# A change to a kernel

A Trainium2 kernel in raw Bass. Each change is traced through the code before it is run; then its result is given, and at the end why.

## The inputs

From the reference program:

~~~python
D_MODEL = 1024
BATCH = 1
SEQ = 256
DEPTH = 2
CHUNK = 64
N_BRANCH = 3
POOL_GROUPS = 4
POOL_GW = 128
POOL_W = POOL_GROUPS * POOL_GW
POOL_WINDOWS = (2, 4, 8, 16)
ML_HEADS = 4
ML_DH = 128
ML_W = ML_HEADS * ML_DH
CONV_W = 4
FOX_HEADS = 8
FOX_DH = 64
FOX_W = FOX_HEADS * FOX_DH
Q_BLOCK = 128
D_FF = 2816
N_EXPERTS = 8
TOP_K = 2
D_FF_EXPERT = 3584
MOE_BLOCK = 128
NORM_EPS = 1e-6
IN_SIZES = (POOL_W, ML_W, ML_W, ML_W, ML_W, ML_HEADS, ML_HEADS, FOX_W, FOX_W, FOX_W, FOX_HEADS, N_BRANCH * D_MODEL)
IN_W = sum(IN_SIZES)
N_DENSE = (DEPTH + 1) // 2
N_MOE = DEPTH // 2
DEPTH_2 = 1
HEAD_DIM = 64
RWKV_HEADS = 6
RWKV_W = RWKV_HEADS * HEAD_DIM
D_DECAY_LORA = 64
D_AAA_LORA = 64
D_GATE_LORA = 128
RWKV_SPLITS = (RWKV_W, RWKV_W, RWKV_W, D_DECAY_LORA, D_AAA_LORA, D_GATE_LORA)
RWKV_COLS = sum(RWKV_SPLITS)
GN_EPS = 64e-5
NSA_Q_HEADS = 6
NSA_KV_GROUPS = 2
NSA_Q_PER_KV = NSA_Q_HEADS // NSA_KV_GROUPS
NSA_W = NSA_Q_HEADS * HEAD_DIM
NSA_N_BRANCH = 3
CMP_LEN = 32
def setup_inputs(seed=0):
    out = dict(first_inputs(seed))
    for name, value in second_inputs(seed + 1).items():
        if name != "x":
            out[name + "_2"] = value
    return out
def setup_inputs(seed=0):
    import zlib
    import numpy as np
    out = dict(_drawn_inputs(seed))
    spreads = {}
    factors = {'ml_b_i': 64.0,
     'post_mix_norm_2': 3.577,
     'pre_ffn_norm_2': 3.566,
     'post_ffn_norm_2': 18.462,
     'rw_k_k_2': 27.071,
     'rw_k_a_2': 4.239,
     'rw_gn_w_2': 4.492,
     'rw_gn_b_2': 5.612,
     'cmp_pe_k_2': 64.0,
     'cmp_pe_v_2': 8.0,
     's5_lam_re_2': 64.0,
     's5_lam_im_2': 26.096,
     's5_log_dt_2': 27.136,
     's5_b_re_2': 37.088,
     's5_b_im_2': 36.808,
     's5_c_re_2': 35.6,
     's5_c_im_2': 36.2,
     'conv_b_2': 3.63,
     'ple_norm_2': 35.787}
    for name, (base, spread) in spreads.items():
        noise = np.random.default_rng([zlib.crc32(name.encode()), seed]).standard_normal(out[name].shape)
        drawn = base * np.exp(spread * noise) if base else spread * noise
        out[name] = __import__('jax').numpy.asarray(drawn.astype(out[name].dtype))
    for name, factor in factors.items():
        out[name] = (out[name] * factor).astype(out[name].dtype)
    return out
~~~

## The kernel

This version passes the check below. Parts that the changes do not touch are left out, as marked.

~~~python
from contextlib import ExitStack
import numpy as np
import concourse.bass as bass
from concourse import mybir
F32 = mybir.dt.float32
I32 = mybir.dt.int32
ALU = mybir.AluOpType
ACT = mybir.ActivationFunctionType
AX = mybir.AxisListType
P = 128
T = 256
TT = T // P
D = 1024
# ... lines 14 to 21 left out
FOX_HEADS, FOX_DH = 8, 64
# ... lines 23 to 25 left out
N_EXPERTS, D_FFE = 8, 3584
RW_HEADS, HD, RW_W = 6, 64, 384
# ... lines 28 to 38 left out
        self.sem, self.n = sem, 0
    def on(self, ins, by=1):
        ins.then_inc(self.sem, by)
        self.n += by
        return ins
# ... lines 44 to 46 left out
    def step(self, ins, signal=None):
# ... lines 48 to 52 left out
class Machine:
# ... lines 54 to 57 left out
        sem = lambda name: ctx.enter_context(nc.semaphore(name))
# ... lines 59 to 75 left out
        self.bank = [ctx.enter_context(nc.psum_tensor(f"bank{i}", [P, 512], F32)) for i in range(8)]
# ... lines 77 to 111 left out
        _, kt, n = self.plan[i]
# ... lines 113 to 131 left out
    def mm(self, pe, out, lhsT, rhs, start, stop, signal=None, **kw):
        ins = pe.matmul(out, lhsT, rhs, start=start, stop=stop, **kw)
        if signal is not None:
            signal.on(ins)
        elif self.owed:
            ins.then_inc(self.slabs_used, self.owed)
            self.used += self.owed
            self.owed = 0
        return ins
    def settle(self, pe, signal):
        pe.wait_ge(signal.sem, signal.n)
        if self.owed:
            pe.sem_inc(self.slabs_used, self.owed)
            self.used += self.owed
            self.owed = 0
# ... lines 147 to 149 left out
FOX_FIRST = (("gate", "br"),) * 8
# ... lines 151 to 230 left out
    m.xT = m.sb("xT", [P, KD, T])
    m.hT = m.sb("hT", [P, KD, T])
    m.ident = m.sb("ident", [P, P])
# ... lines 234 to 242 left out
    m.quarter = m.sb("quarter", [P, T])
# ... lines 244 to 375 left out
def par(m, name, at=0, j=0, n=1):
    t, r = m.at[(name, at)]
    return m.param[:, t, r + j:r + j + n]
def rmsnorm(m, src, dst, name, l=0, tmp=None, add_to=None, tiles=KD, width=D, extra=None):
    nc = m.nc
    with ExitStack() as ctx:
# ... lines 382 to 384 left out
        with nc.Block() as block:
            @block.scalar
            def _(act):
                act.activation(sq[:], src, ACT.Square).then_inc(sq_ready.sem, 1)
                act.wait_ge(sum_ready.sem, 1)
                act.activation(rstd[:], m.bank[7][:, 0:T // 4], ACT.Sqrt, scale=1.0 / width, bias=m.eps[:, 0:1]).then_inc(root_ready.sem, 1)
            @block.tensor
            def _(pe):
                pe.wait_ge(sq_ready.sem, 1)
                for k in range(tiles):
                    for j in range(4):
                        m.mm(pe, m.bank[7][32 * j:32 * j + 32, 0:T // 4], m.ones[:, 0:32], sq[:, k, 64 * j:64 * j + 64], k == 0,
# ... lines 397 to 400 left out
            def _(v):
# ... lines 402 to 404 left out
                k_.step(v.tensor_tensor(wide[:].rearrange("p (j n) -> p j n", j=4), m.quarter[:].rearrange("p (j n) -> p j n", j=4),
                                        rstd[:].rearrange("p (j n) -> p j n", j=1).broadcast_to([P, 4, T // 4]), ALU.mult), wide_ready)
                v.wait_ge(spread.sem, 1)
                for k in range(tiles):
                    to = dst[:, k, :] if add_to is None else sq[:, k, :]
                    ins = v.scalar_tensor_tensor(out=to, in0=src[:, k, :], scalar=par(m, name, l, k), in1=m.bank[6][:, 0:T],
# ... lines 411 to 415 left out
                extra(m, block)
            @block.sync
# ... lines 418 to 423 stand in the diff
    for k in range(tiles):
        for j in range(4):
            m.mm(pe, m.bank[7][32 * j:32 * j + 32, 0:T // 4], m.ones[:, 0:32], sq[:, k, 64 * j:64 * j + 64], k == 0,
                 k == tiles - 1, signal if k == tiles - 1 and j == 3 else None)
def widen(m, v, wide, rstd):
    four = lambda x: x.rearrange("p (j n) -> p j n", j=4)
    return v.tensor_tensor(four(wide), four(m.quarter[:]), rstd.rearrange("p (j n) -> p j n", j=1)
                           .broadcast_to([P, 4, T // 4]), ALU.mult)
def projections(m, jobs, evacuate, vector_extra=None, extra=None):
# ... lines 433 to 438 left out
    with nc.Block() as block:
        @block.tensor
        def _(pe):
            for i, (j, q, key, rhs, kt, outs, last) in enumerate(pairs):
# ... lines 443 to 445 left out
                for h, (c, n) in enumerate(outs):
                    for k in range(kt):
                        end = h == len(outs) - 1 and k == kt - 1
                        m.mm(pe, m.bank[i % 4][0:n, h * T:(h + 1) * T], w[:, k, c:c + n], rhs[:, k, :],
# ... lines 450 to 452 left out
            m.settle(pe, pair_ready)
# ... lines 454 to 466 left out
def first_projections(m, l, jobs, put, small_loads):
    nc = m.nc
    pairs = [(key, q, last) for key in jobs for q, last in ((0, False), (2, True))]
    with ExitStack() as ctx:
        xg = m.kept[:]
        rstd, wide = m.sb("norm_rstd", [P, T // 4], ctx=ctx), m.sb("norm_wide", [P, T], ctx=ctx)
        r = m.sb("norm_r", [P, T], ctx=ctx)
        sq_ready, xg_ready, sum_ready, root_ready, wide_ready, spread, r_ready, pair_ready, pair_out, vchain = m.signals(10)
# ... lines 475 to 480 stand in the diff
                        pe.wait_ge(pair_out.sem, i - 3)
                    for h in range(2):
                        for k in range(KD):
                            if l == 0 and i == 0 and h == 0:
                                pe.wait_ge(xg_ready.sem, k + 1)
                            m.mm(pe, m.bank[i % 4][:, h * T:(h + 1) * T], w[:, k, (q + h) * P:(q + h + 1) * P], xg[:, k, :],
# ... lines 487 to 496 left out
                m.settle(pe, pair_ready)
            @block.scalar
            def _(act):
                for h in range(0 if l else 2):
                    act.activation(m.hT[:, 4 * h:4 * h + 4, :], m.xT[:, 4 * h:4 * h + 4, :], ACT.Square).then_inc(sq_ready.sem, 1)
                act.wait_ge(sum_ready.sem, 1)
                act.activation(rstd[:], m.bank[7][:, 0:T // 4], ACT.Sqrt, scale=1.0 / D, bias=m.eps[:, 0:1]).then_inc(root_ready.sem, 1)
# ... lines 504 to 506 left out
            def _(v):
                k_ = Engine(v, vchain.sem)
                for k in range(0 if l else KD):
                    v.tensor_scalar(xg[:, k, :], m.xT[:, k, :], par(m, "mix_norm_g", l, k), None, ALU.mult).then_inc(xg_ready.sem, 1)
# ... lines 511 to 531 left out
def token_major(m, jobs):
    nc = m.nc
    ready, out = m.signals(2)
    with nc.Block() as block:
        @block.tensor
        def _(pe):
            i = 0
            for key, dst, c0, n in jobs:
                w = m.slab(pe, key)
                for t in range(TT):
                    if i >= 4:
                        pe.wait_ge(out.sem, i - 3)
                    for k in range(KD):
                        m.mm(pe, m.bank[i % 4][:, 0:n], m.hT[:, k, t * P:(t + 1) * P], w[:, k, c0:c0 + n], k == 0,
# ... lines 546 to 563 left out
class Filler:
# ... lines 565 to 571 left out
    def make(self, pe):
        m, i = self.m, self.made - self.made0
        kind, n = self.units[self.made]
        bank = m.bank[6 + i % 2]
        if i >= 2:
            pe.wait_ge(self.out.sem, i - 1)
        if kind == "fxv":
            w = m.slab(pe, (self.l, "fxv"))
            for k in range(KD):
                m.mm(pe, bank[:], m.hT[:, k, n * P:(n + 1) * P], w[:, k, :], k == 0, k == KD - 1,
                     self.ready if k == KD - 1 else None)
            last = n == 1
        elif kind == "br":
            b, h, c = n // 8, n // 4 % 2, n % 4
            w = m.slab(pe, (self.l, "br", b, h))
            for k in range(4):
                m.mm(pe, bank[:, 0:T], w[:, k, c * P:(c + 1) * P], self.ys[b][:, k, :], k == 0, k == 3,
                     self.ready if k == 3 else None)
            last = c == 3
        else:
            c = n % 4
            w = m.slab(pe, (self.l, "fxk") if kind == "fxk" else (self.l, "gate", n // 4 % 3, n // 12))
            for k in range(KD):
                m.mm(pe, bank[:, 0:T], w[:, k, c * P:(c + 1) * P], m.hT[:, k, :], k == 0, k == KD - 1,
                     self.ready if k == KD - 1 else None)
            last = c == 3
        if last:
            m.done_with_slab()
        self.made += 1
# ... lines 601 to 603 left out
        bank = self.m.bank[6 + i % 2]
# ... lines 605 to 629 left out
        fill = Filler(m, l, fk, fv, logits, (y_pool, y_ml), br)
# ... lines 631 to 665 left out
def local_mixers(m, l, u, cs, dT, wgrp, wsm, y_pool, raw, qk, mv, mo, fq, gi, gf, ff):
    nc = m.nc
    with ExitStack() as ctx:
# ... lines 669 to 675 left out
        with nc.Block() as block:
# ... lines 677 to 709 left out
            def _(act):
# ... lines 711 to 717 left out
                act.activation(ex[0:4, 0, :], ab[0:4, 0, :], ACT.Exp, scale=-1.0).then_inc(exp_ready.sem, 1)
                act.activation(ex[0:8, 1, :], ab[0:8, 1, :], ACT.Exp, scale=-1.0).then_inc(exp_ready.sem, 1)
# ... lines 720 to 728 left out
                for i in range(2):
                    act.wait_ge(pair_ready.sem, i + 3)
                    act.activation(fq[:, 2 * i:2 * i + 2, :], m.bank[(7, 0)[i]][:].rearrange("p (c n) -> p c n", c=2), ACT.Copy,
                                   scale=FOX_DH ** -0.5)
# ... lines 733 to 790 left out
def mlstm(m, l, ctx, qk, mv, mo, gi, gf, y_ml, fill):
# ... lines 792 to 805 left out
    with nc.Block() as block:
# ... lines 807 to 851 left out
        def _(act):
            def weights(i):
                b = i % 2
                act.wait_ge(e_ready.sem, i + 1)
                act.activation(floor[:, b, :], m.bank[0 + b][:, T:2 * T], ACT.Exp, scale=-1.0).then_inc(floor_ready.sem, 1)
# ... lines 857 to 863 left out
            for i in range(ML_HEADS):
# ... lines 865 to 869 left out
                act.activation(sq[:, b, :], h[:, b, :], ACT.Square).then_inc(sq_ready.sem, 1)
# ... lines 871 to 881 left out
        def _(pe):
# ... lines 883 to 888 left out
            def scores(i):
                b = i % 2
                if i >= 2:
                    pe.wait_ge(head_out.sem, i - 1)
                pe.matmul(m.bank[0 + b][:, 0:T], m.onehot[0:4, i, :], M[:], start=True, stop=True)
                pe.matmul(m.bank[0 + b][:, T:2 * T], m.onehot[0:4, i, :], FM[:], start=True, stop=True).then_inc(bc_ready.sem, 1)
                pe.matmul(m.bank[2 + b][:, 0:T], qk[:, 4 + i, 0:P], qk[:, i, :], start=True, stop=True)
                pe.matmul(m.bank[2 + b][:, T:384], qk[:, 4 + i, P:T], qk[:, i, P:T], start=True, stop=True).then_inc(qk_ready.sem, 1)
            scores(0)
            scores(1)
            fill.make(pe)
            for i in range(ML_HEADS):
# ... lines 901 to 907 left out
                fill.make(pe)
                fill.make(pe)
                pe.wait_ge(sq_ready.sem, i + 1)
                pe.matmul(m.bank[b][:, 0:T], m.ones[:], sq[:, b, :], start=True, stop=True).then_inc(ms_ready.sem, 1)
                fill.make(pe)
                if i + 1 < ML_HEADS:
                    fill.make(pe)
                if i + 2 < ML_HEADS:
                    scores(i + 2)
# ... lines 917 to 920 left out
def attention(m, name, ctx, heads, put, fill=None, early=None):
    nc = m.nc
    n = len(heads)
    S = m.sb(f"S_{name}", [P, 2, 384], ctx=ctx)
# ... lines 925 to 928 left out
    sc_ready, vchain, s_ready, max_ready, x_ready, p_ready, pt_ready, pt_out, o_ready, o_out = m.signals(10)
    if fill:
        fill.start()
    if early:
        early.start()
    share = [len(FOX_FIRST[i] + FOX_SECOND[i]) for i in range(FOX_HEADS)]
    with nc.Block() as block:
        @block.tensor
        def _(pe):
            def scores(i):
                q, k = heads[i]["q"], heads[i]["k"]
                b, hp, kp = i % 2, heads[i]["half"] * 64, heads[i]["kw"] * 64
                assert hp == kp
                if i >= 2:
                    pe.wait_ge(s_ready.sem, i - 1)
                row = heads[i].get("row")
                for t, (c, s) in enumerate(((0, P), (P, T))):
                    ins = pe.matmul(m.bank[b][:, c:c + s], q[0][hp:hp + 64, q[1], t * P:(t + 1) * P],
                                    k[0][kp:kp + 64, k[1], 0:s], start=True, stop=row is None)
                    if row is not None:
                        ins = pe.matmul(m.bank[b][:, c:c + s], row[0], row[1][:, 0:s], start=False, stop=True)
                ins.then_inc(sc_ready.sem, 1)
            for _ in FOX_LEAD if fill else ():
                fill.make(pe)
# ... lines 953 to 962 stand in the diff
                pe.transpose(m.bank[2 + b][:, 0:P], X[:, b, 0:P], m.ident[:])
                pe.transpose(m.bank[2 + b][:, P:T], X[:, b, P:T], m.ident[:])
                pe.transpose(m.bank[2 + b][:, T:384], X[:, b, T:384], m.ident[:]).then_inc(pt_ready.sem, 1)
                for _ in FOX_SECOND[i] if fill else ():
                    fill.make(pe)
# ... lines 968 to 970 left out
                if i >= 4 and i % 2 == 0:
                    pe.wait_ge(o_out.sem, i // 2 - 1)
# ... lines 973 to 978 stand in the diff
            def soften(i):
                b = i % 2
                v.wait_ge(sc_ready.sem, i + 1)
# ... lines 982 to 988 left out
            for i in range(n):
# ... lines 990 to 1000 left out
                if early and i == n - 1:
                    early.gated(v, k, slice(2, 4))
# ... lines 1003 to 1005 left out
        if early:
            @block.gpsimd
            def _(g):
                early.weigh(g)
        @block.scalar
        def _(act):
# ... lines 1012 to 1024 left out
            for j in range(share[n - 1] if fill else 0):
                fill.move(act)
                if early and j < 3:
                    early.gate(act, j)
# ... lines 1029 to 1067 left out
def merge(m, l, ctx, y_fox, gates, br, router):
# ... lines 1069 to 1071 left out
    added, sq_done, xg_done, sums_ready, part_out, tok_ready, root_ready, turned = m.signals(8)
    part_sums = m.sb(f"part_sums_{l}", [P, T], ctx=ctx) if router else None
    with m.nc.Block() as block:
        @block.tensor
        def _(pe):
# ... lines 1077 to 1114 left out
            else:
                sums(3)
                pe.wait_ge(added.sem, 2)
# ... lines 1118 to 1127 left out
        def _(act):
# ... lines 1129 to 1133 left out
            for q in range(4):
                act.wait_ge(added.sem, q + 1)
                act.activation(squares[:, 2 * q:2 * q + 2, :], m.xT[:, 2 * q:2 * q + 2, :], ACT.Square).then_inc(sq_done.sem, 1)
            if router:
                act.wait_ge(tok_ready.sem, 1)
                act.activation(router.r, m.bank[1][:, 0:32].rearrange("p (t n) -> p t n", t=TT)[:, :, N_EXPERTS], ACT.Sqrt,
                               scale=1.0 / D, bias=m.eps[:, 0:1]).then_inc(root_ready.sem, 1)
# ... lines 1141 to 1145 left out
        def _(v):
# ... lines 1147 to 1163 left out
            for q in range(4):
                v.wait_ge(pair_ready.sem, q + 1)
                ins = v.tensor_tensor(m.xT[:, 2 * q:2 * q + 2, :], m.xT[:, 2 * q:2 * q + 2, :],
                                      m.bank[4 + q][:].rearrange("p (c n) -> p c n", c=2), ALU.add)
                k.step(ins, added)
                for c in (2 * q, 2 * q + 1):
                    to = m.hT if router else m.kept
                    v.tensor_scalar(to[:, c, :], m.xT[:, c, :], par(m, "ffn_norm_g", l, c), None, ALU.mult)\
                        .then_inc(xg_done.sem, 1)
            if router:
# ... lines 1174 to 1177 left out
                for t in range(TT):
                    ins = v.scalar_tensor_tensor(out=router.lg[:, t, :], in0=m.bank[1][:, 16 * t:16 * t + N_EXPERTS],
# ... lines 1180 to 1182 left out
        def _(sp):
            if router:
                sp.dma_start(router.w[:, :, 0:N_EXPERTS], m.a["moe_w_router"][0].rearrange("(k p) e -> p k e", p=P))\
# ... lines 1186 to 1189 left out
def embed(m, pe, i, bank, signal=None):
    w = m.slab(pe, ("2", "ple"))
    for h in range(2):
        for k in range(PLE // P):
            m.mm(pe, m.bank[bank][:, h * T:(h + 1) * T], w[:, k, (2 * i + h) * P:(2 * i + h + 1) * P], m.ple_T[:, k, :],
                 k == 0, k == PLE // P - 1, signal if h == 1 and k == PLE // P - 1 else None)
def gated_ffn(m, name, norm, l, keys, act_tile, act_tile_v, tail, extra_bufs, post=None, extra=None):
# ... lines 1197 to 1200 left out
    with ExitStack() as ctx:
# ... lines 1202 to 1210 left out
        with nc.Block() as block:
            @block.tensor
            def _(pe):
                slab = lambda which, f: m.slab(pe, (keys[which], f // 4 * 512))
                def down(f):
                    pe.wait_ge(act_ready.sem, f + 1)
                    w = slab(2, f)
                    for c in range(KD):
                        signal = down_done if c == KD - 1 else tail_ready if f == nf - 1 and c % 2 else None
                        m.mm(pe, m.bank[4 + c // 2][:, (c % 2) * T:(c % 2 + 1) * T], w[:, f % 4, c * P:(c + 1) * P],
                             act[:, f % 4, :], f == 0 and c % 2 == 0, f == nf - 1, signal, skip_group_check=True)
# ... lines 1222 to 1229 stand in the diff
                    if f == RAW_BLOCKS:
                        pe.wait_ge(h_ready.sem, KD)
                    for h in range(2):
                        w = slab(h, f)
                        for k in range(KD):
                            if post and f == 0 and h == 0:
                                pe.wait_ge(xg_ready.sem, k + 1)
                            m.mm(pe, m.bank[f % 4][:, h * T:(h + 1) * T], w[:, k, (f % 4) * P:(f % 4 + 1) * P],
# ... lines 1238 to 1248 left out
                    if post and f == nf - 1:
                        pe.wait_ge(act_ready.sem, nf - 2)
                        pe.wait_ge(m.load_in[4], 16)
                        for k in range(PLE // P):
                            for t in range(TT):
                                ins = pe.transpose(m.bank[3][:, k * T + t * P:k * T + (t + 1) * P],
                                                   m.ple_in[:, t, k * P:(k + 1) * P], m.ident[:])
# ... lines 1256 to 1259 left out
                if post:
                    pe.wait_ge(p_in.sem, 1)
                    embed(m, pe, 0, 2)
                    for q in range(4):
                        pe.wait_ge(last_sq.sem, q + 1)
                        for c in (2 * q, 2 * q + 1):
                            for j in range(4):
                                m.mm(pe, m.bank[0][32 * j:32 * j + 32, 0:T // 4], m.ones[:, 0:32], xg[:, c, 64 * j:64 * j + 64],
# ... lines 1268 to 1274 left out
                m.settle(pe, down_done)
            @block.scalar
            def _(act_e):
                k = Engine(act_e, achain.sem)
                root = lambda n: act_e.activation(rstd[:], m.bank[7][:, 0:T // 4], ACT.Sqrt, scale=1.0 / D,
# ... lines 1280 to 1282 left out
                for c in range(KD if post else 0):
                    act_e.wait_ge(x_ready.sem, c // 2 + 1)
                    act_e.activation(xg[:, c, :], m.xT[:, c, :], ACT.Copy, scale=par(m, norm, l, c)).then_inc(xg_ready.sem, 1)
                    act_e.activation(m.hT[:, c, :], m.xT[:, c, :], ACT.Square).then_inc(sq_ready.sem, 1)
# ... lines 1287 to 1292 left out
                for q in range(0 if post else 4):
                    act_e.wait_ge(h_out.sem, q + 1)
                    act_e.activation(m.hT[:, 2 * q:2 * q + 2, :], m.xT[:, 2 * q:2 * q + 2, :], ACT.Square)
# ... lines 1296 to 1450 left out
        self.selT = sb("selT", [P, GRP, T])
# ... lines 1452 to 1455 left out
        self.ye = sb("ye", [P, GRP, T])
# ... lines 1457 to 1461 left out
class Prepared:
# ... lines 1463 to 1536 left out
    def vector(self, v, part):
# ... lines 1538 to 1541 left out
        if part == 0:
            v.tensor_copy(LR, par(m, "s5_lam_re_2", 0, 0, NT))
            k.step(v.tensor_copy(LI, par(m, "s5_lam_im_2", 0, 0, NT)))
# ... lines 1545 to 1591 left out
class Routes:
    def __init__(self, m, x, ctx):
# ... lines 1594 to 1598 left out
        self.diag = x.selT[:, 0:TT, 0:P]
    def start(self):
        self.vchain, self.gchain, self.consts, self.mask_ready, self.pos_ready, self.e_ready, self.top_ready, self.h_out, \
            self.first_sel, self.diag_ready, self.rb_ready, self.rb_out = self.m.signals(12)
# ... lines 1603 to 1609 stand in the diff
    w_in, some_ready, pair_ready, sig_ready, hid_ready, down_done, step_added, steps_ready = m.signals(8)
    index_ready, token_ready, pchain = m.signals(3)
    picked, brought = (Signal(x) for x in m.fetch)
# ... lines 1613 to 1621 left out
    with nc.Block() as block:
        @block.tensor
        def _(pe):
            def locate(e):
                pe.wait_ge(token_ready.sem, 1)
                pe.wait_ge(sel_ready.sem, e)
                for t in range(TT):
                    m.mm(pe, m.bank[4][:, 0:CAP], x.token[:, t, :], x.sel[:, t, :], t == 0, t == TT - 1,
                         gath if t == TT - 1 else None)
            def gather(e):
                for g in range(GRP):
                    for t in range(TT):
                        for cg in range(4):
                            end = g == GRP - 1 and t == TT - 1 and cg == 3
                            m.mm(pe, m.bank[4 + g // 2][32 * cg:32 * cg + 32, (g % 2) * T:(g % 2 + 1) * T],
                                 x.sel[:, t, 32 * g:32 * g + 32], x.h_tok[:, t, cg * T:(cg + 1) * T], t == 0 and g % 2 == 0,
                                 t == TT - 1, gath if end else None, skip_group_check=True)
            def expand(key, e, w, banks, ready, q0=0, q1=KD // 2):
                nb = waves(e)[w][1]
                for q in range(q0, q1):
                    s = m.slab(pe, (key, e, w, q))
                    for kk in range(2):
                        k = 2 * q + kk
                        for g in range(GRP):
                            for cg in range(4):
                                end = k == KD - 1 and g == GRP - 1 and cg == 3
                                m.mm(pe, banks[g][32 * cg:32 * cg + 32, 0:32 * nb], x.he[:, e % 2, g, k, :],
                                     chunk(s[:, kk, :], cg, nb), k == 0, k == KD - 1, ready if end else None,
                                     skip_group_check=True)
                    m.done_with_slab()
            def contract(e, w):
                nb = waves(e)[w][1]
                for b in range(nb):
                    s = m.slab(pe, ("ed", e, w, b // 4))
                    for g in range(GRP):
                        for cg in range(4):
                            first, last = w == 0 and b == 0, w == 1 and b == nb - 1
                            end = last and g == GRP - 1 and cg == 3
                            m.mm(pe, DN[g // 2][32 * cg:32 * cg + 32, (g % 2) * T:(g % 2 + 1) * T], x.actT[w][:, g, b, :],
                                 s[:, b % 4, cg * T:(cg + 1) * T], first and g % 2 == 0, last, d_done if end else None,
# ... lines 1662 to 1664 left out
            def bring():
                pe.wait_ge(weighed.sem, 2)
                for t in range(TT):
                    for c in range(KD):
                        ins = pe.transpose(SC[c // 2][:, c % 2 * T + t * P:c % 2 * T + (t + 1) * P],
# ... lines 1670 to 1676 stand in the diff
                    for g in range(GRP):
# ... lines 1678 to 1684 stand in the diff
                    e = (n % 2) * 4 + j
                    m.mm(pe, DN[j // 2][:, (j % 2) * T:(j % 2 + 1) * T], m.onehot[0:8, e, :], x.rowT[:, n // 2, :], True, True,
                         sp_ready if j == 3 else None)
# ... lines 1688 to 1700 left out
            for i, src in enumerate((x.pos, x.g)):
                for t in range(TT):
                    c = i * T + t * P
                    m.mm(pe, m.bank[6][0:8, c:c + P], src[:, t, :], m.ident[:], True, True,
                         rows_ready if i == 1 and t == 1 else None)
            for t in range(TT):
                m.mm(pe, m.bank[7][:, t * P:(t + 1) * P], m.ones[:], rt.diag[:, t, :], True, True, rt.rb_ready if t else None)
            for e in range(N_EXPERTS):
# ... lines 1709 to 1737 left out
                if e + 1 < N_EXPERTS:
                    locate(e + 1)
                if e == LAST:
# ... lines 1741 to 1748 stand in the diff
                    for k in range(KD):
                        ins = pe.matmul(m.bank[b][:, 0:T], w[:, k, :], m.hT[:, k, :], start=k == 0, stop=k == KD - 1)
                ins.then_inc(pair_ready.sem, 1)
                pe.wait_ge(hid_ready.sem, i + 1)
                for q in range(KD):
# ... lines 1754 to 1759 stand in the diff
                act.wait_ge(sp_ready.sem, n + 1)
                for j in range(2):
# ... lines 1762 to 1764 left out
            for q in range(4):
                part = x.h_tok[:, q // 2, :].rearrange("p (c b r) -> p b c r", c=4, r=32)[:, q % 2 * 4:q % 2 * 4 + 4]
                act.activation(part, m.bank[2 + q][:].rearrange("p (b c r) -> p b c r", c=4, r=32), ACT.Copy,
                               scale=router.r[:, q // 2:q // 2 + 1]).then_inc(rt.h_out.sem, 1)
# ... lines 1769 to 1776 left out
            for e in range(N_EXPERTS):
                if e:
                    act.wait_ge(d_done.sem, e)
                    if e >= 2:
                        act.wait_ge(written.sem, 64 * (e - 1))
                    act.activation(x.ye[:, 0:2, :], DN[0][:].rearrange("p (g n) -> p g n", g=2), ACT.Copy).then_inc(ye_ready.sem, 1)
                    act.wait_ge(ye_ready.sem, 2 * e)
                    for cg in range(4):
                        act.dma_start(x.y_rows[(e - 1) * CAP:e * CAP, cg * T:(cg + 1) * T].rearrange("(g r) n -> r g n", r=32),
                                      x.ye[32 * cg:32 * cg + 32]).then_inc(written.sem, 16)
# ... lines 1787 to 1799 left out
            act.wait_ge(d_done.sem, N_EXPERTS)
            act.wait_ge(written.sem, 64 * LAST)
            act.activation(x.ye[:, 0:2, :], DN[0][:].rearrange("p (g n) -> p g n", g=2), ACT.Copy).then_inc(ye_ready.sem, 1)
# ... lines 1803 to 1806 left out
        def _(v):
# ... lines 1808 to 1824 left out
            def combine(e):
                v.wait_ge(d_done.sem, e + 1)
                if e:
                    v.wait_ge(written.sem, 64 * e)
                v.tensor_copy(x.ye[:, 2, :], DN[1][:, 0:T]).then_inc(ye_ready.sem, 1)
# ... lines 1830 to 1832 left out
                for g in range(GRP):
                    ins = v.scalar_tensor_tensor(out=x.selT[:, g, :], in0=x.spread[:, 0, e, :], scalar=x.slot[:, g:g + 1],
# ... lines 1835 to 1856 left out
                k.step(v.scalar_tensor_tensor(out=x.h_tok[:, t, :], in0=x.second, scalar=x.pair_g[:, t, 1:2], in1=x.h_tok[:, t, :],
                                              op0=ALU.mult, op1=ALU.add), weighed)
            def add(n):
# ... lines 1860 to 1866 stand in the diff
                nf = D_FFE // P
                v.memset(x.rank[:], 1.0)
                k.step(v.tensor_scalar(x.active[:], x.count[:], float(CAP), None, ALU.is_gt))
                k.step(v.tensor_tensor_scan(x.rank[:], x.rank[:], x.active[:], 0.0, ALU.mult, ALU.add))
                jn = x.ids[:, 0, 0:N_EXTRA].rearrange("p (j a) -> p j a", a=1).broadcast_to([1, N_EXTRA, N_EXPERTS])
# ... lines 1872 to 1878 left out
                k.step(v.tensor_scalar(x.stepf[:, 3 * N_STEPS:], x.rank[:, N_EXPERTS - 1:], float(nf), 1.0, ALU.mult, ALU.add))
                v.tensor_copy(x.steps[:], x.stepf[:]).then_inc(steps_ready.sem, 1)
                v.tensor_scalar(x.spread[:, 0, N_EXPERTS, :], x.spread[:, 0, N_EXPERTS - 1, :], -1.0, float(2 * CAP - 1),
                                ALU.mult, ALU.add)
                v.tensor_copy(x.spread[:, 1, N_EXPERTS, :], x.spread[:, 1, N_EXPERTS - 1, :])
# ... lines 1884 to 1907 left out
            for t in range(TT):
                v.scalar_tensor_tensor(out=x.g[:, t, :], in0=rt.ex[:, t, :], scalar=d12[:, t, :], in1=mask[:, t, :],
                                       op0=ALU.mult, op1=ALU.mult)
                ins = v.tensor_scalar(rt.diag[:, t, :], m.ident[:], router.r[:, t:t + 1], None, ALU.mult)
            r_.step(ins, rt.diag_ready)
            k.step(v.tensor_reduce(x.diag[:], m.ident[:].rearrange("p (c n) -> p n c", c=4), AX.X, ALU.add))
# ... lines 1914 to 1919 left out
            for e in range(N_EXPERTS):
# ... lines 1921 to 1925 left out
                for w, (b0, nb) in enumerate(waves(e)):
# ... lines 1927 to 1939 left out
                    if w == 0 and e + 1 < N_EXPERTS:
# ... lines 1941 to 1944 left out
                if e + 1 < N_EXPERTS:
# ... lines 1946 to 1948 left out
                if e + 1 < N_EXPERTS:
                    gathered(e + 1)
# ... lines 1951 to 1957 stand in the diff
                v.scalar_tensor_tensor(out=x.some, in0=one(0), scalar=float(CAP), in1=one(1), op0=ALU.is_ge,
                                       op1=ALU.mult).then_inc(some_ready.sem, 1)
# ... lines 1960 to 1965 left out
                v.wait_ge(down_done.sem, i + 1)
                for q in range(4):
# ... lines 1968 to 1973 stand in the diff
            k.step(g.memset(rt.tri[:], 1.0))
            k.step(g.affine_select(out=rt.tri[:], in_=rt.tri[:], compare_op=ALU.is_gt, fill=0.0, base=0,
# ... lines 1976 to 1982 left out
            for i in range(2):
                k.step(g.iota(x.ids[:, i, :], pattern=[[1, N_EXPERTS]], base=1 - i, channel_multiplier=0,
                              allow_small_or_imprecise_dtypes=True))
            k.step(g.memset(x.stepf[:], 0.0))
            k.step(g.memset(x.stepf[:, 0:1], float(N_EXPERTS)))
            k.step(g.memset(x.stepf[:, N_STEPS:N_STEPS + 1], float(N_EXPERTS - 1)))
# ... lines 1989 to 2002 left out
            for e in range(1, N_EXPERTS):
# ... lines 2004 to 2009 left out
            g.wait_ge(he_ready.sem, N_EXPERTS)
# ... lines 2011 to 2018 left out
        def _(sp):
# ... lines 2020 to 2027 left out
            sp.wait_ge(at_ready.sem, half * N_EXPERTS)
            sp.wait_ge(weighed.sem, 2)
            sp.wait_ge(prep.masks_done.sem, 1)
            sp.sem_inc(step_added.sem, 1)
            with sp.Fori(0, count(sp)) as i:
                e = sp.value_load(x.steps[0:1, bass.ds(i + N_STEPS, 1)], min_val=0, max_val=N_EXPERTS - 1)
                f = sp.value_load(x.steps[0:1, bass.ds(i + 2 * N_STEPS, 1)], min_val=0, max_val=D_FFE // P - 1)
                sp.wait_ge(step_added.sem, i + 1)
# ... lines 2036 to 2056 left out
class Second:
# ... lines 2058 to 2094 left out
    def project(self):
# ... lines 2096 to 2099 left out
        xg1, xg, sq1, sq2 = slot(5, 0, KD, T), self.gates[:, 0:KD, :], mixT, rw[:, 0:KD, :]
# ... lines 2101 to 2111 left out
        with ExitStack() as ctx:
# ... lines 2113 to 2123 left out
            xg_ready, xg1_ready, squared, sum_ready, root_ready, rsum_ready, spread, h_done, bc_turned, bc_out = m.signals(10)
            moved = lambda eng, key, n: eng.wait_ge(rota.out.sem, at[key] + n)
            with m.nc.Block() as block:
                @block.tensor
                def _(pe):
# ... lines 2129 to 2158 left out
                    pe.wait_ge(squared.sem, 2)
                    sums(sq1, 7)
                    pe.wait_ge(squared.sem, 4)
# ... lines 2162 to 2186 left out
                    pe.transpose(m.bank[5][:, 0:64], hidT, m.ident[0:64, 0:64]).then_inc(hid_turned.sem, 1)
# ... lines 2188 to 2231 left out
                    for b3 in range(3):
                        b = rota.bank(pe)
                        for j in range(4):
                            h, t = 2 * b3 + j // 2, j % 2
                            ins = pe.transpose(b[0:N_CMP, j * P:(j + 1) * P], S[:, 2 * h + t, 0:N_CMP], m.ident[:])
# ... lines 2237 to 2243 left out
                    m.settle(pe, rota.ready)
                @block.scalar
                def _(act):
                    def copy(dst, n=P, w=T, scale=1.0):
                        b = rota.take(act)
                        rota.out.on(act.activation(dst, b[0:n, 0:w], ACT.Copy, scale=scale))
                    def raw_in(n):
                        if n >= 4:
                            act.wait_ge(shifted.sem, n - 3)
                        copy(raw[:, n % 4, 1:])
# ... lines 2254 to 2261 stand in the diff
                    root_ready.on(act.activation(r2, rsum, ACT.Sqrt, scale=1.0 / D, bias=m.eps[:, 0:1]))
                    act.wait_ge(spread.sem, 1)
                    for h in range(2):
# ... lines 2265 to 2269 left out
                    bc_out.on(act.activation(self.CT[2], m.bank[4][:, T:2 * T].rearrange("p (a n) -> p a n", a=2), ACT.Copy,
                                             scale=-1.0))
# ... lines 2272 to 2280 left out
                    act.activation(t1, kk, ACT.Square).then_inc(sq_ready.sem, 1)
# ... lines 2282 to 2294 left out
                    for j in range(3):
                        copy(q[:, j, :], scale=HD ** -0.5)
# ... lines 2297 to 2304 left out
                    for p in range(3):
                        b = rota.take(act)
                        rota.out.on(act.activation(sw[:, p, :], b[:, 0:T], ACT.Sigmoid, bias=par(m, "rw_w0_2", 0, p)))
                        b = rota.take(act)
                        rota.out.on(act.activation(av[:, p, :], b[:, 0:T], ACT.Sigmoid, bias=par(m, "rw_a0_2", 0, p)))
# ... lines 2310 to 2316 left out
                    act.activation(t1, t1, ACT.Exp, scale=-1.0).then_inc(exps.sem, 1)
# ... lines 2318 to 2331 left out
                def _(v):
                    s = Engine(v, vchain.sem)
                    def shift(j, key, n):
# ... lines 2335 to 2337 left out
                        s.step(v.scalar_tensor_tensor(out=rw[:, j, :], in0=rw[:, j, :], scalar=par(m, "shift_mu_2", 0, j),
                                                      in1=raw[:, b, 1:T + 1], op0=ALU.mult, op1=ALU.add), shifted)
                    for i in range(KD):
                        xg_ready.on(v.tensor_scalar(xg[:, i, :], m.xT[:, i, :], par(m, "final_norm_g", 0, i),
                                                    par(m, "pre_mix_norm_2", 0, i), ALU.mult, ALU.mult))
                    for i in range(KD):
                        xg1_ready.on(v.tensor_scalar(xg1[:, i, :], m.xT[:, i, :], par(m, "final_norm_g", 0, i), None, ALU.mult))
# ... lines 2345 to 2357 left out
                    for i in range(KD):
                        h_done.on(v.tensor_tensor(m.hT[:, i, :], xg[:, i, :], rs[:, 0, :], ALU.mult))
                        if i in (3, 5, 7):
                            j = i // 2 - 1
# ... lines 2362 to 2367 stand in the diff
                    for j in range(3):
                        shift(3 + j, "k", j)
                    for p in range(3):
                        ins = v.tensor_scalar(kk[:, p, :], k[:, p, :], par(m, "rw_k_k_2", 0, p), None, ALU.mult)
# ... lines 2372 to 2380 left out
                    for p in range(3):
                        ins = v.tensor_scalar(t2[:, p, :], av[:, p, :], -1.0, par(m, "rw_k_a_2", 0, p), ALU.add, ALU.mult)
                    s.step(ins)
                    s.step(v.scalar_tensor_tensor(out=k, in0=t2, scalar=1.0, in1=k, op0=ALU.add, op1=ALU.mult))
                    for p in range(3):
                        ins = v.tensor_scalar(bonus[:, p, :], k[:, p, :], par(m, "rw_r_k_2", 0, p), None, ALU.mult)
# ... lines 2387 to 2467 left out
    def attend(self):
# ... lines 2469 to 2485 left out
        with ExitStack() as ctx:
# ... lines 2487 to 2490 left out
            mat_ready, mat_out, turned, turned_out, lm_ready, x_in, p_ready, pp_out, dx_ready, dxt_ready, x_out, xt_out, \
                sc_ready, s_ready, max_ready, e_ready, sm_ready, pt_ready, pt_out, o_ready, o_out, vchain, gchain, late_ready, late_out, late_in, angled, summed = m.signals(28)
# ... lines 2493 to 2498 left out
            with m.nc.Block() as block:
                @block.tensor
                def _(pe):
# ... lines 2502 to 2511 left out
                    def scores(i):
                        h, br = i % NSA_HEADS, i // NSA_HEADS
                        hp = R2[h % 2]
                        key = 2 + br + (0 if h // 3 == h % 2 else 4)
                        if i >= 2:
                            pe.wait_ge(s_ready.sem, i - 1)
                        for t, (c, s) in enumerate(((0, P), (P, T))):
                            ins = pe.matmul(m.bank[i % 2][:, c:c + s], q[hp, h // 2, t * P:(t + 1) * P], kv[hp, key, 0:s],
                                            start=True, stop=True)
                        sc_ready.on(ins)
# ... lines 2522 to 2628 left out
                def _(v):
# ... lines 2630 to 2634 left out
                    def soften(i):
                        b = i % 2
                        v.wait_ge(sc_ready.sem, i + 1)
# ... lines 2638 to 2700 left out
                def _(act):
# ... lines 2702 to 2719 left out
                    for i, (src, dst, t) in enumerate(turns):
                        act.wait_ge(turned.sem, i + 1)
                        turned_out.on(act.activation(dst[:, t, :], m.bank[4 + i % 4][:, 0:RW_W], ACT.Copy,
                                                     scale=-1.0 if src is self.beta else 1.0))
# ... lines 2724 to 2787 left out
    def scan(self):
# ... lines 2789 to 2794 left out
        R = flat_(self.PP).rearrange("p (t n) -> p t n", t=TT)
# ... lines 2796 to 2803 left out
        with ExitStack() as ctx:
# ... lines 2805 to 2817 left out
            with m.nc.Block() as block:
# ... lines 2819 to 3056 left out
                def _(act):
# ... lines 3058 to 3078 left out
                    act.activation(sq, O, ACT.Square).then_inc(sq_ready.sem, 1)
                    act.wait_ge(var_ready.sem, 1)
                    for p in range(3):
                        ins = act.activation(sq[:, p, :], m.bank[2 + p // 2][:, (p % 2) * T:(p % 2 + 1) * T], ACT.Sqrt,
                                             scale=1.0 / HD, bias=m.eps[:, 1:2])
# ... lines 3084 to 3126 left out
def last_norms(m):
    nc, a = m.nc, m.a
    ORDER = (0, 2, 1, 3, 4, 6, 5, 7)
    with ExitStack() as ctx:
# ... lines 3131 to 3135 left out
        with nc.Block() as block:
# ... lines 3137 to 3177 left out
            def _(act):
# ... lines 3179 to 3184 left out
                act.activation(g[:], e[:], ACT.Square).then_inc(sq_ready.sem, 1)
                act.wait_ge(sum_ready.sem, 1)
                act.activation(r2[:], m.bank[7][:, T // 4:T // 2], ACT.Sqrt, scale=1.0 / D, bias=m.eps[:, 0:1]).then_inc(root_ready.sem, 1)
# ... lines 3188 to 3193 left out
            def _(v):
# ... lines 3195 to 3200 left out
                for k in range(KD):
                    k_.step(v.scalar_tensor_tensor(out=sq[:, k, :], in0=m.hT[:, k, :], scalar=par(m, "post_ffn_norm_2", 0, k),
                                                   in1=m.bank[6][:, 0:T], op0=ALU.mult, op1=ALU.mult))
                    v.tensor_tensor(m.xT[:, k, :], m.xT[:, k, :], sq[:, k, :], ALU.add).then_inc(x_ready.sem, 1)
# ... lines 3205 to 3210 left out
                for i, n in enumerate(ORDER):
                    v.wait_ge(sig_ready.sem, i + 1)
                    k_.step(v.tensor_tensor(e[:, n, :], e[:, n, :], g[:, n, :], ALU.mult))
                    v.tensor_tensor(e[:, n, :], e[:, n, :], m.xT[:, n, :], ALU.add).then_inc(out_ready.sem, 1)
# ... lines 3215 to 3268 left out
~~~

## The check

Each version is built for the chip and then run in the instruction-level simulator with its race detector on. The run must end, and the outputs must be finite and agree with the reference within bounds. A version can fail by a data race, a semaphore race, a deadlock, NaN or inf, wrong values, a read of memory that it has not written, or a refusal by the build. The simulator fills memory that was never written with NaN and refuses most reads of bytes that still belong to an earlier tile.

## Change 1, to the kernel above

~~~diff
--- before.py
+++ after.py
@@ -418,6 +418,9 @@
             def _(sp):
                 m.prefetch(sp)
         m.end_block()
+def stay_awake(m, pe, bank, n):
+    for _ in range(n):
+        pe.matmul(m.bank[bank][:, 0:T], m.ident[:], m.quarter[:], start=True, stop=True)
 def compact(x, n):
     return x.rearrange("p (c n) -> p c n", c=1).broadcast_to([P, n, x.shape[1]])
 def quarter_sums(m, pe, sq, tiles, signal):
@@ -475,6 +478,7 @@
         with nc.Block() as block:
             @block.tensor
             def _(pe):
+                stay_awake(m, pe, 5, 3 if l else 4)
                 for i, (key, q, last) in enumerate(pairs):
                     w = m.slab(pe, (l, key))
                     if i >= 4:
@@ -953,10 +957,11 @@
             scores(0)
             for i in range(n):
                 b, hp = i % 2, heads[i]["half"] * 64
-                if i + 1 < n:
-                    scores(i + 1)
-                for _ in FOX_FIRST[i] if fill else ():
-                    fill.make(pe)
+                for j in range(len(FOX_FIRST[i]) + 1 if fill else 1):
+                    if j == (1 if fill and i == 0 else 0) and i + 1 < n:
+                        scores(i + 1)
+                    if j < (len(FOX_FIRST[i]) if fill else 0):
+                        fill.make(pe)
                 pe.wait_ge(p_ready.sem, i + 1)
                 if i >= 2:
                     pe.wait_ge(pt_out.sem, i - 1)
@@ -973,6 +978,8 @@
                 pe.matmul(o[op:op + 64, 0:T], heads[i]["v"][:, 0, :], PT[:, b, 0:T], start=True, stop=True)
                 pe.matmul(o[op:op + 64, P:T], heads[i]["v"][:, 1, :], PT[:, b, T:384], start=False, stop=True,
                           skip_group_check=True).then_inc(o_ready.sem, 1)
+            if early:
+                stay_awake(m, pe, 0, 4)
         @block.vector
         def _(v):
             k = Engine(v, vchain.sem)
@@ -1222,8 +1229,10 @@
                     if f % 4 == 3 or f == nf - 1:
                         m.done_with_slab()
                 if post:
+                    stay_awake(m, pe, 5, 2)
                     pe.wait_ge(wide_ready.sem, 1)
                     spread.on(pe.matmul(m.bank[6][:, 0:T], m.ones[:], wide[:], start=True, stop=True))
+                    stay_awake(m, pe, 5, 4)
                 for f in range(nf):
                     if f >= 4:
                         pe.wait_ge(act_ready.sem, f - 3)
@@ -1603,7 +1612,7 @@
 def experts(m, x, prep, router, rt):
     nc = m.nc
     G, U, DN = m.bank[0:3], m.bank[3:6], m.bank[6:8]
-    SC = [m.bank[i] for i in range(4)]
+    SC, LAST_SC = [m.bank[i] for i in range(4)], [m.bank[i] for i in range(4, 8)]
     chunk = lambda ap, cg, nb: ap.rearrange("p (b c r) -> p c b r", c=4, r=32)[:, cg]
     gath, he_ready, g_ready, sg_ready, u_ready, mul_done, at_ready, d_done, ye_ready, sc_ready, added, sel_ready, selT_ready, \
         rows_ready, rows_out, sp_ready, sp_out, vchain = m.signals(18)
@@ -1670,7 +1679,6 @@
                                            x.h_tok[:, t, c * P:(c + 1) * P], m.ident[:])
                 sc_ready.on(ins)
             def scatter(e):
-                pe.wait_ge(added.sem, 1)
                 pe.wait_ge(ye_ready.sem, 2 * (e + 1))
                 pe.wait_ge(selT_ready.sem, 1)
                 for hf in range(2):
@@ -1678,7 +1686,7 @@
                         for cg in range(4):
                             r = slice(32 * cg, 32 * cg + 32)
                             end = hf == 1 and g == GRP - 1 and cg == 3
-                            m.mm(pe, SC[cg][:, hf * T:(hf + 1) * T], x.ye[r, g, hf * P:(hf + 1) * P], x.selT[r, g, :],
+                            m.mm(pe, LAST_SC[cg][:, hf * T:(hf + 1) * T], x.ye[r, g, hf * P:(hf + 1) * P], x.selT[r, g, :],
                                  g == 0, g == GRP - 1, sc_ready if end else None, skip_group_check=True)
             def spread(n):
                 for j in range(4):
@@ -1741,8 +1749,8 @@
                     bring()
                 pe.wait_ge(at_ready.sem, half * e + half)
                 contract(e, 1)
-            scatter(N_EXPERTS - 1)
-            m.settle(pe, sc_ready)
+            m.settle(pe, d_done)
+            pe.wait_ge(added.sem, 1)
             with pe.Fori(0, count(pe)) as i:
                 pe.wait_ge(w_in.sem, i * 48 + 48)
                 for b, w in ((4, wg), (5, wu)):
@@ -1754,6 +1762,8 @@
                     ins = pe.matmul(m.bank[q // 2][:, (q % 2) * T:(q % 2 + 1) * T], x.wd[:, q * P:(q + 1) * P], x.hidden,
                                     start=True, stop=True)
                 ins.then_inc(down_done.sem, 1)
+            scatter(N_EXPERTS - 1)
+            m.settle(pe, sc_ready)
         @block.scalar
         def _(act):
             def spread_out(n):
@@ -1860,7 +1870,7 @@
                 v.wait_ge(sc_ready.sem, n)
                 for cg in range(4):
                     ins = v.tensor_tensor(m.xT[:, 2 * cg:2 * cg + 2, :], m.xT[:, 2 * cg:2 * cg + 2, :],
-                                          SC[cg][:].rearrange("p (c n) -> p c n", c=2), ALU.add)
+                                          (SC, LAST_SC)[n - 1][cg][:].rearrange("p (c n) -> p c n", c=2), ALU.add)
                 ins.then_inc(added.sem, 1)
             def plan_steps():
                 wide = lambda ap: ap.rearrange("p (a c) -> p a c", a=1).broadcast_to([1, N_EXTRA, N_EXPERTS])
@@ -1951,7 +1961,6 @@
                 if e in (3, 5):
                     prep.vector(v, e // 2 - 1)
             combine(N_EXPERTS - 1)
-            add(2)
             with v.Fori(0, count(v)) as i:
                 c = v.value_load(x.steps[0:1, bass.ds(i, 1)], min_val=0, max_val=N_EXPERTS)
                 one = lambda part: x.spread[:, part, bass.ds(c, 1), :].rearrange("p a n -> p (a n)")
@@ -1968,6 +1977,8 @@
                     ins = v.tensor_tensor(m.xT[:, 2 * q:2 * q + 2, :], m.xT[:, 2 * q:2 * q + 2, :],
                                           m.bank[q][:].rearrange("p (c n) -> p c n", c=2), ALU.add)
                 ins.then_inc(step_added.sem, 1)
+                v.wait_ge(step_added.sem, i + 2)
+            add(2)
         @block.gpsimd
         def _(g):
             k = Engine(g, rt.gchain.sem)
@@ -2254,8 +2265,9 @@
                     for h in range(2):
                         squared.on(act.activation(sq1[:, 4 * h:4 * h + 4, :], m.xT[:, 4 * h:4 * h + 4, :], ACT.Square))
                     for h in range(2):
-                        act.wait_ge(xg1_ready.sem, 4 * h + 4)
-                        squared.on(act.activation(sq2[:, 4 * h:4 * h + 4, :], xg1[:, 4 * h:4 * h + 4, :], ACT.Square))
+                        for i in range(4 * h, 4 * h + 4):
+                            ins = act.activation(sq2[:, i, :], m.xT[:, i, :], ACT.Square, scale=par(m, "final_norm_g", 0, i))
+                        squared.on(ins)
                     act.wait_ge(sum_ready.sem, 1)
                     root_ready.on(act.activation(r1, m.bank[7][:, 0:T // 4], ACT.Sqrt, scale=1.0 / D, bias=m.eps[:, 0:1]))
                     act.wait_ge(rsum_ready.sem, 1)
@@ -2362,6 +2374,7 @@
                             v.wait_ge(rota.ready.sem, j + 1)
                             rota.out.on(v.tensor_tensor(kv[:, j, :], m.bank[j][:, 0:T], rs[:, 0, :], ALU.mult))
                     v.wait_ge(xg1_ready.sem, KD)
+                    v.wait_ge(squared.sem, 4)
                     v.wait_ge(root_ready.sem, 4)
                     for i in range(KD):
                         v.tensor_tensor(m.xT[:, i, :], xg1[:, i, :], rs[:, 1, :], ALU.mult)
~~~

### Trace

**Step 1. Hunks in order.**
- New `stay_awake`: n fp32 matmuls of `m.ident` by `m.quarter` into columns 0:T of one bank.
- `first_projections`: 3 or 4 of them into bank 5, at the head of the PE stream.
- `attention`: `scores(i + 1)` and `fill.make` interleaved anew; four dummies into bank 0 after the last head if `early`.
- `gated_ffn`, `post`: 2 and 4 dummies into bank 5 around `spread`.
- `experts`: `LAST_SC` = banks 4-7; `scatter` loses `added >= 1`, writes `LAST_SC` and moves behind the PE `Fori`; `settle(d_done)` and `added >= 1` stand before the loop. `add(2)` moves behind the vector `Fori`, which gains `step_added >= i + 2`.
- `project`: `sq2` squared from `m.xT` scaled by `final_norm_g`; the `xg1_ready` wait leaves ScalarE; VectorE gains `squared >= 4`.

**Step 2. Dummy operands.** `ident` is [128,128] and `quarter` [128,256], both in SBUF; the output is [128,256] fp32, 1 KiB of a 2 KiB bank. This is legal. Are they written before the first block with `l == 0`? Their writers are left out. In that block VectorE reads `m.xT` and `par(...)` with only its `Engine` line printed before, and ScalarE squares `m.xT` with no wait, so loads finish in an earlier block. That makes set-up there plausible, without proving it for `ident` and `quarter`.

**Step 3. Bank 5 in `first_projections`.** The pairs use `m.bank[i % 4]`, banks 0-3; the root reads bank 7. No printed line here reads bank 5. The dummies overwrite each other on PE alone, where matmuls complete in program order.

**Step 4. Bank 5 in `gated_ffn`.** `down` uses banks 4-7. For c = 2, f = 0 it writes bank 5 with start True, clearing that bank's bits; c = 3 then has start False and finds its columns clear, so it overwrites. The Trainium skill's PSUM page gives this rule: the first flag clears the whole bank's bits in the written quadrants. Dummies come before every `down`, and `spread` writes bank 6. Dummy data cannot leak into the sum.

**Step 5. Attention order.** Every `FOX_FIRST[i]` has two units. With fill, i = 0 runs range(3): make; `scores(1)`, make; nothing. i = 3: `scores(4)`, make; make; nothing. i = 7: no scores, two makes. Without fill, range(1) gives only `scores(i + 1)`. All scores and units appear once. Could the delayed `scores(1)` deadlock? From the third make of the block on, a make waits for a unit two back to be moved. PE requires `p_ready >= 1` only later, and `scores(0)` is already issued. A cycle would need ScalarE to withhold a lead unit's move until head 1 is scored; lines 1012-1024 are left out, so that link is not shown. For i >= 1 the order is the old one.

**Step 6. Bank 0 at the end of attention.** Head 6 scores into bank 0, head 7 into bank 1. Before the dummies PE has passed `p_ready >= 8`, and for `scores(7)` earlier only `s_ready >= 6`. Does p 8 cover softening 6? Probabilities of head 7 follow its own softening, which follows head 6's on VectorE's strict FIFO. Filler banks are 6 and 7. The printed consumers leave bank 0 free.

**Step 7. Experts, PE order.** At e = LAST `bring` fills banks 0-3 (`sc_ready` 1), then `contract(7, 1)`. `settle(d_done)` waits for 8 and pays `owed` into `slabs_used`, which the old scatter's first unsignalled `mm` would have paid. The loop uses raw `pe.matmul`, so the accounts stay balanced. `added >= 1` precedes the loop, so down products in banks 0-3 come after `add(1)` has read them. Gate and up write banks 4 and 5, which are U banks; `at_ready >= half * 8` covers the last readers.

**Step 8. Scatter after the loop.** Writes go to banks 4-7. Banks 4 and 5: each trip waits `hid_ready >= i + 1`, and hidden is formed from both pair results. Banks 6 and 7 are DN: `ye_ready >= 16` needs both copies of expert 7, from ScalarE and VectorE. U readers remain covered by `at_ready`. For cg = 0, g = 0, hf = 0, start True clears bank 4; hf = 1 starts again in other columns after hf 0's group has ended, so nothing is lost.

**Step 9. Deadlock?** VectorE's loop waits for `down_done`, which PE issues without needing `add(2)`. After it, PE scatters, needing `ye_ready` and `selT_ready`, both raised by `combine(7)` or ScalarE before their loops. `sc_ready` becomes 2 and `add(2)` proceeds. SP's printed waits before its loop are `at_ready`, `weighed`, `masks_done`; none names `added` 2.

**Step 10. `m.xT` and `step_added`.** SP adds 1. Trip 0: VectorE's last add makes 2, and the wait is for 2. Trip 1: 3 and 3; a last trip i: i + 2. Only VectorE adds after SP's one, so no other increments can meet the wait. `add(2)` thus follows every loop update. `add(1)` reaches `added` 1, PE, then `sc_ready` 2, then `add(2)`. The first loop update follows `add(1)` through `added` and `down_done`. `(SC, LAST_SC)[n - 1]` selects banks 0-3 for n = 1 and 4-7 for n = 2.

**Step 11. Lifetime of `ye` and `selT`.** They must now survive the loop. SP's loads of trip 0 already could run during the old scatter, as no SP wait printed ahead of them follows it. `x.some` and `x.hidden`, however, were written after it, and now before. Both are written without `[:]`, hence likely views; their definitions are left out. `selT` and `ye` are separate `sb` allocations in print, although `rt.diag` is a view of `selT`. No printed loop line writes them.

**Step 12. `project`.** (g x) squared equals the old square of `xg1`. The scale is a [P,1] operand, as already used with Copy. Four instructions share one increment on the last; the Trainium skill calls ScalarE's queue strict FIFO, and its semaphore fires at completion. Counts: `sq1` gives 2, `sq2` gives 4, matching the PE waits. VectorE's overwrite of `m.xT` now waits for `squared >= 4`, closing the new read against that write. ScalarE's squares wait on nothing VectorE does later, so there is no cycle. `par("final_norm_g")` is read by VectorE in this block with no printed wait, so it is resident.

**Step 13. Weighing.** No printed line yields a fault. The riskiest new access is `add(2)` on `m.xT` after dynamic updates, closed by `v.wait_ge(step_added.sem, i + 2)`; the new `m.xT` reads in `project` are closed by `v.wait_ge(squared.sem, 4)`. What remains open is, among other things, a view for `x.hidden` or `x.some` over `selT` or `ye`, and the initialisation of `ident` and `quarter`. The forecast is that the version passes.

Verdict before the run: it passes the check (chance of passing: 80 in 100).

### Result

The version passed the check.

## Why change 1 passed

A near version failed with a data race:

~~~text
RaceCondition: Single-core race (core 0)
READ(xT) without proper synchronization with prior op WRITE(xT) which is DVE instruction #802, but this READ is only synchronized with DVE instructions through #801.
Prior Instruction I-12092 : DVE TensorTensor wait:S[phase0_23]>=R[DVE_tmp_12077] out=[dt.float32@xT_set:[[2048, 128], [1, 512]]] in=[dt.float32@xT_set:[[2048, 128], [1, 512]], dt.float32@bank0_set:[[512, 128], [1, 512]]] op=AluOpType.add 
Current Instruction I-12099 : DVE TensorTensor wait:S[phase0_9]>=2 out=[dt.float32@xT_set:[[2048, 128], [1, 512]]] in=[dt.float32@xT_set:[[2048, 128], [1, 512]], dt.float32@bank4_set:[[512, 128], [1, 512]]] op=AluOpType.add 
~~~

From that version to this one:

~~~diff
--- before.py
+++ after.py
@@ -1978,4 +1978,5 @@
                                           m.bank[q][:].rearrange("p (c n) -> p c n", c=2), ALU.add)
                 ins.then_inc(step_added.sem, 1)
+                v.wait_ge(step_added.sem, i + 2)
             add(2)
         @block.gpsimd
~~~

The easiest place to break was `m.xT` between the vector `Fori` and the moved `add(2)`. The loop ends with VectorE adds into `m.xT`, the last with `.then_inc(step_added.sem, 1)`, and `add(2)` reads and rewrites the same columns.

The semaphore starts from SP's single increment, so trip i brings it to i + 2. `v.wait_ge(step_added.sem, i + 2)` therefore holds VectorE until that trip's last add has completed.

The near version lacks only that line. Its message pairs I-12092, an add into `xT` from `bank0_set` (the loop's q = 0 add), with I-12099, which waits for 2 and reads `bank4_set` (the first add of `add(2)`). The wait on `sc_ready` does not cover it: PE scatters after its own loop, whose last trip needs `hid_ready` but not the `step_added` increment of that same trip. The message says DVE is synchronized only through #801, while the write is #802.

The rule comes from the message and from the Trainium skill's VectorE page: queue order and the DRAIN do not make a same-engine read after write safe. Before the change `add(2)` stood ahead of the loop; what ordered the loop's adds after it is partly in left-out lines. A chip run: not run.

The trace in hindsight. The forecast was right. Step 10 decided it: SP's 1 plus one per trip gives 2 after trip 0, 3 after trip 1, i + 2 after trip i, which the new wait demands before `add(2)`. Steps 7 to 9 recount well: `d_done` 8, `sc_ready` 1 then 2, `ye_ready` 16.

Step 2 rested on unseen writers of `ident` and `quarter`, step 5 on ScalarE lines left out, step 9 partly on unseen ScalarE order, and step 11 on the unseen definitions of `x.some` and `x.hidden`. The pass settles all four for the simulator, not for a chip. Step 10 could have said that `sc_ready` 2 does not imply completion of the last loop add.

To carry over. When an add that reads an accumulator is moved behind a loop that updates it on the same VectorE queue, check for a wait on the completion of the loop's last update, and count its value for the last trip.
